# A change to a kernel

A Trainium2 kernel in raw Bass. Each change is traced through the code before it is run; then its result is given, and at the end why.

## The inputs

From the reference program:

~~~python
D_MODEL = 1024
BATCH = 1
SEQ = 256
DEPTH = 2
N_MIXERS = 4
D_FF = 2816
EPS = 1e-6
S5_GROUP = 16
S5_GROUPS = D_MODEL // S5_GROUP
S5_STATE = 64
DT_MIN = 1e-3
DT_MAX = 1e-1
CONV_W = 31
GM_CHUNK = 128
GM_E = 2 * D_MODEL
GM_HEADS = 8
HEAD_DIM = 64
AT_HEADS = D_MODEL // HEAD_DIM
PATTERNS = ((128, 1), (512, 4), (2048, 16))
N_PATTERNS = len(PATTERNS)
BLOCK = 128
NUM_BUCKETS = 32
MAX_DISTANCE = 2048
N_A_LAYERS = DEPTH // 2
N_B_LAYERS = DEPTH - N_A_LAYERS
ALPHA = (2.0 * DEPTH) ** 0.25
BETA = (8.0 * DEPTH) ** -0.25
LN_EPS = 1e-5
NEG_INF = -1e30
RET_HEADS = 4
RET_QK_DIM = D_MODEL // RET_HEADS
RET_V_DIM = 2 * D_MODEL // RET_HEADS
RET_CHUNK = 128
RET_IN = 2 * RET_HEADS * RET_QK_DIM + 2 * RET_HEADS * RET_V_DIM
NSA_HEADS = 16
NSA_GROUPS = 4
NSA_REP = NSA_HEADS // NSA_GROUPS
NSA_HEAD_DIM = D_MODEL // NSA_HEADS
N_BRANCH = 3
CMP_STRIDE = 16
CMP_LEN = 2 * CMP_STRIDE
CMP_HIDDEN = 256
SLC_BLOCK = 64
SLC_TOPK = 16
WINDOW = 512
Q_BLOCK = 128
PEER_HEADS = 8
def setup_inputs(seed=0):
    out = dict(first_inputs(seed))
    for name, value in second_inputs(seed + 1).items():
        if name != "x":
            out[name + "_2"] = value
    return out
def setup_inputs(seed=0):
    import zlib
    import numpy as np
    out = dict(_drawn_inputs(seed))
    spreads = {}
    factors = {'s5_a_re': 200.0,
     's5_b_glu': 8.0,
     'cv_b_in': 6.198,
     'cv_dw_b': 3.854,
     'cv_ln_b': 6.541,
     'cv_b_out': 4.499,
     'ada_b_2': 3.247,
     'kv_ada_b_2': 29.218,
     'cmp_pe_2': 8.0,
     'cmp_b1_2': 64.0,
     's5_a_im': 15.884,
     's5_log_dt': 15.933,
     's5_b_re': 23.762,
     's5_b_im': 24.406,
     's5_c_re': 23.658,
     's5_c_im': 24.693}
    for name, (base, spread) in spreads.items():
        noise = np.random.default_rng([zlib.crc32(name.encode()), seed]).standard_normal(out[name].shape)
        drawn = base * np.exp(spread * noise) if base else spread * noise
        out[name] = jnp.asarray(drawn.astype(out[name].dtype))
    for name, factor in factors.items():
        out[name] = (out[name] * factor).astype(out[name].dtype)
    return out
~~~

## The kernel

This version passes the check below. Parts that the changes do not touch are left out, as marked.

~~~python
# ... lines 1 to 4 stand in the diff
ALU = mybir.AluOpType
ACT = mybir.ActivationFunctionType
AX = mybir.AxisListType
F32 = mybir.dt.float32
F32R = mybir.dt.float32r
U32 = mybir.dt.uint32
I32 = mybir.dt.int32
P = 128
D = 1024
KC = D // P
T = 256
# ... lines 16 to 18 left out
RING = 4
# ... lines 20 to 25 left out
TAPS = 31
RH, RDK, RDV = 4, 256, 512
NG, NR, HD = 4, 4, 64
NH = NG * NR
CS, CL, CHID = 16, 32, 256
NCMP = T // CS - 1
# ... lines 32 to 38 stand in the diff
WARM, WARM_LN = 22, 24
# ... lines 40 to 46 stand in the diff
STEP = 4
NQ = T // STEP
MOD_BUFS = 4
# ... lines 50 to 66 left out
class Ring:
    def __init__(self, k, total):
# ... lines 69 to 71 left out
        self.lo_done = k.nc.alloc_semaphore("lo_done")
        self.used = k.nc.alloc_semaphore("used")
        self.early = k.nc.alloc_semaphore("early")
        self.issued = self.next = self.n_early = self.split_to = 0
    def take(self, n):
        first = self.next
        self.next += n
        return first
# ... lines 80 to 83 left out
    def wait_split(self, pe, n, half, i=0):
        pe.wait_ge(self.lo_done, 2 * n + half + 1 + 2 * RING * i)
    def wait_used(self, eng, n, more=0):
        eng.wait_ge(self.used, 2 * n + 2 + 2 * more)
    def split_hi(self, act, n, i=0, halves=(0, 1)):
        act.wait_ge(self.landed[n % RING], 16 * (n // RING + 1) + 16 * i)
        for half in halves:
            if not known(i) or n >= 2:
                act.wait_ge(self.used, 2 * n + half - HALVES + 1 + 2 * RING * i)
            act.activation(self.part(n, half, 0), self.raw(n, half), ACT.Copy).then_inc(self.hi_done, 1)
    def split_lo(self, v, n, i=0, halves=(0, 1)):
        for half in halves:
            v.wait_ge(self.hi_done, 2 * n + half + 1 + 2 * RING * i)
            v.tensor_tensor(self.part(n, half, 1), self.raw(n, half), self.part(n, half, 0).bitcast(F32),
                            ALU.subtract).then_inc(self.lo_done, 1)
    def lo_parts(self, eng, first, begin, end):
        if begin:
            eng.wait_ge(self.lo_done, 2 * (first + begin))
        def tile(f, j, i):
            self.split_lo(eng, first + begin + j, i)
        rounds(eng, end - begin, RING, tile)
    def stream(self, sp, early=(), late=()):
        for dst, src in early:
            sp.dma_start(dst, src).then_inc(self.early, 16)
            self.n_early += 16
        end = min(self.total, self.next + RING)
# ... lines 110 to 117 left out
        turns = (end - n - (2 * RING if late else 0)) // RING
# ... lines 119 to 123 left out
        for dst, src in late:
# ... lines 125 to 135 left out
def stage(k, names):
# ... lines 137 to 142 left out
        def _(pool):
            pool.drain()
    numbers = sorted(x.num for x in sems.values())
    begin = 0
    for at in range(1, len(numbers) + 1):
# ... lines 148 to 155 left out
        self.eng, self.sem, self.n = eng, sem, 0
# ... lines 157 to 164 left out
def known(v):
    return isinstance(v, int)
def rounds(eng, n, unroll, body):
# ... lines 168 to 174 left out
        first = full * unroll
    else:
        first = unroll
# ... lines 178 to 180 left out
    at = COLS[name]
    return k.cols[:, at + i:at + i + 1] if known(i) else k.cols[:, bass.ds(i + at, 1)]
def bc(ap, shape):
    return ap.broadcast_to(shape)
# ... lines 185 to 187 left out
        def _(sp):
            k.w.stream(sp)
        @block.tensor
        def _(pe):
            for c2 in range(KC // 2):
                for c in (2 * c2, 2 * c2 + 1):
                    for tt in range(TT):
                        at = (c % 2) * T + tt * P
                        last = pe.transpose(k.ps[:, 4 + c2, at:at + P], src[:, tt, c * P:(c + 1) * P], k.ident[:, :])
                last.then_inc(s["turned"], 1)
        two = lambda ap: ap.rearrange("p (c t) -> p c t", c=2)
        @block.scalar
        def _(act):
            for c2 in range(KC // 2):
                act.wait_ge(s["turned"], c2 + 1)
                act.activation(k.hT[:, 0, 2 * c2:2 * c2 + 2, :], two(k.ps[:, 4 + c2, :]), ACT.Copy).then_inc(s["hi"], 1)
        @block.vector
        def _(v):
            for c2 in range(KC // 2):
                v.wait_ge(s["hi"], c2 + 1)
                v.tensor_tensor(k.hT[:, 1, 2 * c2:2 * c2 + 2, :], two(k.ps[:, 4 + c2, :]),
                                k.hT[:, 0, 2 * c2:2 * c2 + 2, :].bitcast(F32), ALU.subtract)
def split_columns(k, src, n=KC):
    with stage(k, "hi") as (s, block):
        dst = [part(k, p, n, src.shape[2]) for p in range(2)]
        @block.sync
        def _(sp):
            k.w.stream(sp)
        @block.scalar
        def _(act):
            for h in range(2):
                c = slice(h * n // 2, (h + 1) * n // 2)
                act.activation(dst[0][:, c], src[:, c], ACT.Copy).then_inc(s["hi"], 1)
        @block.vector
        def _(v):
            for h in range(2):
                c = slice(h * n // 2, (h + 1) * n // 2)
                v.wait_ge(s["hi"], h + 1)
                v.tensor_tensor(dst[1][:, c], src[:, c], dst[0][:, c].bitcast(F32), ALU.subtract)
# ... lines 227 to 230 left out
        last = pe.matmul(out, a(x), b(y), start=start and x + y == 0, stop=stop and x == 1)
# ... lines 232 to 234 left out
        rows = out.rearrange("(a p) n -> p a n", p=P)
# ... lines 236 to 240 left out
        def _(sp):
            sp.dma_start(k.row[:, 0, :], k.dram["rows"][ROWS[ln_g]]).then_inc(s["g_in"], 16)
            sp.dma_start(k.row[:, 1, :], k.dram["rows"][ROWS[ln_b]]).then_inc(s["b_in"], 16)
            for n, (tt, cols) in enumerate(pieces):
                sp.wait_ge(s["finished"], n + 1)
                sp.dma_start(rows[:, tt, cols], k.x[:, tt, cols]).then_inc(s["out_done"], 16)
            sp.wait_ge(s["out_done"], 16 * len(pieces))
        @block.scalar
        def _(act):
            load_root_table(k, act)
            for tt in range(TT):
                act.wait_ge(s["moments"], tt + 1)
                act.activation(root(tt), aggr(tt)[:, 1:2], ACT.Sqrt, bias=k.eps[:, 2:3]).then_inc(s["rooted"], 1)
# ... lines 254 to 304 left out
        bank = (0, 1, 2, 2, 3, 3, 7, 7)
        turned = lambda kc: k.ps[:, bank[kc], (kc % 2) * T:(kc % 2) * T + T]
# ... lines 307 to 392 left out
        at = kc // 2 % 2 * T
# ... lines 394 to 403 left out
        half = lambda ap, h: ap[:, h * HALF:(h + 1) * HALF]
# ... lines 405 to 515 left out
    def __init__(self, k, src, other=None):
        self.k, self.src, self.other, self.more = k, src, other, None
    def enter(self, s, block, first, done):
        k, src, other = self.k, self.src, self.other
        @block.scalar
        def _(act):
            def gelu(kc):
                act.wait_ge(s["e_sum"], kc + 1)
                act.activation(src[:, kc, :], src[:, kc, :], ACT.Gelu_apprx_tanh).then_inc(s["e_func"], 1)
# ... lines 525 to 554 left out
def splitting(k, block, first, n, after=None, act_first=None, entry=None, ahead=0, beside=None):
# ... lines 556 to 596 left out
    half = quarter // 2
# ... lines 598 to 601 left out
        last = products(pe, out, lambda lo: k.w.part(n, half, lo)[:, q * P:(q + 1) * P],
                        lambda lo: k.hT[:, lo, kc, :], start=kc == 0, stop=kc == KC - 1)
# ... lines 604 to 606 left out
def column_product(k, pe, n, out, i=0, columns=None):
    for half in range(2):
# ... lines 609 to 616 left out
def paired_column_product(k, pe, n, out, i=0):
    for half in range(2):
        k.w.wait_split(pe, n, half, i)
        for q in range(KC // 2):
            kc = half * (KC // 2) + q
            hi, lo = (k.w.part(n, half, p)[:, q * P:(q + 1) * P] for p in range(2))
# ... lines 623 to 629 left out
def row_product(k, pe, n, out, lhsT, start, stop, i=0):
    for half in range(2):
        k.w.wait_split(pe, n, half, i)
        for tt in range(TT):
            last = products(pe, out(tt, half), lambda lo: lhsT(lo, tt), lambda lo: k.w.part(n, half, lo), start, stop)
        last.then_inc(k.w.used, 1)
def project_columns(k, n, evacuate, early=(), entry=None, ahead=0, finish=None):
    first = k.w.take(n)
    with stage(k, "stored " + (entry.sems if entry else "")) as (s, block):
# ... lines 639 to 641 left out
        def _(sp):
            k.w.stream(sp, early)
        @block.tensor
        def _(pe):
            def tile(f, j, i):
                if not known(f) or f >= 4:
                    pe.wait_ge(s["stored"], f - 3)
                column_product(k, pe, first + j, k.ps[:, 4 + j % 4, 0:T], i,
                               s["e_lo"] if entry and known(f) and f == 0 else None)
            rounds(pe, n, RING, tile)
# ... lines 652 to 660 left out
        beside = finished if finish else (lambda v, f: entry.rows(v, s, f)) if isinstance(entry, ModEntry) else None
        splitting(k, block, first, n, after, entry=entry, ahead=ahead, beside=beside)
def project_rows(k, groups=1, evacuate=None, start=True, stop=True, ahead=0, late=(), entry=None, beside=None):
    n = KC * groups
    first = k.w.take(n)
    with stage(k, "stored beside " + (entry.sems if entry else "")) as (s, block):
# ... lines 667 to 669 left out
        def _(sp):
            k.w.stream(sp, (), late)
# ... lines 672 to 689 left out
        splitting(k, block, first, n, after if evacuate else None, ahead=ahead, entry=entry,
                  beside=beside and (lambda v, f: beside(v, s["beside"], f)))
# ... lines 692 to 694 left out
        self.k, self.row, self.rows, self.n = k, first_row, rows, KC * rows
# ... lines 696 to 698 left out
        at = MOD_AT + D * (m % MOD_BUFS)
# ... lines 700 to 736 left out
class ModSums:
    def __init__(self, k, parts, kept, bank, norms, s):
        self.k, self.kept, self.bank, self.norms, self.s = k, kept, bank, norms, s
        self.rows = [(p.row + r, p.acc[r]) for p in parts for r in range(p.rows)]
        self.gates = [(n, row) for n, (row, acc) in enumerate(self.rows) if row in GATES]
        self.first = self.rows[0][0]
    def sums(self, pe, begin=0, end=None):
        k, n_rows = self.k, len(self.rows)
        end = n_rows if end is None else end
# ... lines 746 to 751 left out
    def turns(self, pe):
        k = self.k
        pe.wait_ge(self.s["m_out"], 2)
        for kc in range(KC):
            last = pe.transpose(k.ps[:, self.bank, kc * MOD_ROWS:(kc + 1) * MOD_ROWS], self.kept[:, kc * P:(kc + 1) * P],
                                k.ident[0:MOD_ROWS, 0:MOD_ROWS])
        last.then_inc(self.s["m_turned"], 1)
    def scalar(self, act, between=None):
        k = self.k
        for half in range(2):
# ... lines 762 to 765 left out
        for n, row in self.gates:
# ... lines 767 to 773 left out
    def stored(self, sp):
# ... lines 775 to 790 left out
            st.link(pool.tensor_tensor(gain, gain, of_ln("ln_g"), ALU.mult))
HELD_SEMS = "h_stored"
class HeldUps:
# ... lines 794 to 805 stand in the diff
    def scalar(self, act, begin, end):
        for f in range(begin, end):
# ... lines 808 to 853 stand in the diff
    first = k.w.take(n_tiles)
    steady = first + 2 * ups
    BODY = 4
    done = k.w.split_before(first)
# ... lines 858 to 864 stand in the diff
        def _(sp):
            k.w.stream(sp, early, late)
        def turns(i):
            return i * (BODY * per // RING)
        @block.tensor
        def _(pe):
            def up(f, bank, n, i):
                if not known(f) or f >= 4:
                    pe.wait_ge(s["summed" if paired else "multiplied"], f - 3)
# ... lines 874 to 878 left out
            def down(f, buf, n, i, start=False, stop=False):
                pe.wait_ge(s["gated"], f + 1)
                row_product(k, pe, n, lambda tt, half: k.ps[:, 2 * tt + half, :],
                            lambda lo, tt: k.gatedT[:, buf, lo, tt * P:(tt + 1) * P], start, stop, turns(i))
            def both(g, j, i):
# ... lines 884 to 889 stand in the diff
            for f in (items - 2, items - 1):
                down(f, f % 2, first + n_tiles - items + f, 0, stop=f == items - 1)
        def splits_beside(eng, split, post, work, done):
            at = 0
            def some(n):
                nonlocal at
                for _ in range(n):
                    if at >= done:
                        split(eng, first + at, 0)
                    work(eng, at, s)
# ... lines 900 to 908 stand in the diff
            for n in range(done, 2 * ups):
                split(eng, first + n, 0)
            post(0, 0)
# ... lines 912 to 922 stand in the diff
                close(items - 1, items - 1)
            for n in range(2):
                split(eng, first + n_tiles - 2 + n, 0)
        @block.scalar
        def _(act):
            def item(f, j):
                if known(f) and f == 0:
                    k.w.wait_used(act, first + ups - 1)
                elif known(f) and f == 1:
                    k.w.wait_used(act, first + 2 * ups - 1)
                else:
                    k.w.wait_used(act, steady + ups - 1 - 2 * per, f * per)
                if not known(f) or f >= 2:
                    act.wait_ge(s["gated"], f - 1)
                if paired:
                    act.activation(k.acted[:, j % 2, :], k.ps[:, 4 + j % 4, T:2 * T], ACT.Copy).then_inc(s["low_out"], 1)
                else:
                    act.activation(k.acted[:, j % 2, :], k.ps[:, 4 + j % 4, 0:T], func).then_inc(s["activated"], 1)
            def close(f, j):
                act.wait_ge(s["summed"], f + 1)
                act.activation(k.acted[:, j % 2, :], k.acted[:, j % 2, :], func).then_inc(s["activated"], 1)
# ... lines 944 to 951 left out
        def _(v):
            def add(f, j):
                v.wait_ge(s["low_out"], f + 1)
                v.tensor_tensor(k.acted[:, j % 2, :], k.acted[:, j % 2, :], k.ps[:, 4 + j % 4, 0:T], ALU.add).then_inc(s["summed"], 1)
            def item(f, j):
                v.wait_ge(s["activated"], f + 1)
                v.tensor_tensor(k.acted[:, j % 2, :], k.acted[:, j % 2, :], factor(f, j % 4), ALU.mult).then_inc(s["multiplied"], 1)
            if beside:
                splits_beside(v, k.w.split_lo, item, beside.vector, done)
            else:
                splits(v, k.w.split_lo, add if paired else item, done, item if paired else None)
            if ahead:
                k.w.split_lo(v, first + n_tiles)
        @block.gpsimd
# ... lines 966 to 971 stand in the diff
                                   ALU.subtract).then_inc(s["gated_hi"], 1)
                pool.wait_ge(s["gated_hi"], f + 1)
                pool.tensor_tensor(k.gatedT[:, j % 2, 1, :], k.acted[:, j % 2, :], k.gatedT[:, j % 2, 0, :].bitcast(F32),
                                   ALU.subtract).then_inc(s["gated"], 1)
# ... lines 976 to 978 left out
def ffn(k, i, j, entry, early=(), beside=None, ahead=1):
    gated_mlp(k, FF // P, 2, ACT.Silu, lambda f, b: k.ps[:, 4 + b, T:2 * T], early, beside=beside, entry=entry, ahead=ahead,
              late=row_loads(k, f"post{i}{2 * j}") if ahead else ())
# ... lines 982 to 985 left out
class ScanLayout:
    def __init__(self, k):
        big = k.big
        of_tiles = lambda at: big[:, at:at + 4096].rearrange("p (s m) -> p s m", s=ST)
        self.into = [of_tiles(2048 + 4096 * n) for n in range(2)]
        self.turned = [of_tiles(10240 + 4096 * n) for n in range(2)]
# ... lines 992 to 1000 left out
        acted = k.acted[:, :, :].rearrange("p b t -> p (b t)")
        self.skip = [acted, picks[:, 0:512]]
        self.mult = picks[:, 512:768]
        self.work = [big[:, 0:512], big[:, 512:1024], acted]
        self.z = [big[:, 1024:1536], big[:, 1536:2048]]
class ScanTables:
    sems = "bc_in dt_exp mag_exp red sines zeroed table summed placed"
    def __init__(self, k):
        big = k.big
        self.k, self.par, self.at = k, s5_par(k), ScanLayout(k)
# ... lines 1011 to 1052 left out
        for dst, at, h in self.places[b]:
# ... lines 1054 to 1062 left out
    def work(self, v, s):
        k, par, at = self.k, self.par, self.at
        st = Steps(v, s["table"])
        q = lambda n: par[:, n, :]
        tt = lambda o, a, b, op: st.link(v.tensor_tensor(q(o), q(a), q(b), op))
# ... lines 1068 to 1156 left out
        for n in range(6):
            m = 1 << n
            lo, hi = slice(0, m), slice(m, 2 * m)
# ... lines 1160 to 1186 left out
    at = ScanLayout(k)
    into, turned, outof, inner, chunks = at.into, at.turned, at.outof, at.inner, at.chunks
    cols_of = lambda name, n: k.cols[:, COLS[name]:COLS[name] + n]
    first = k.w.take(KC)
    entry = Entry(k, 1, True, 0.5)
# ... lines 1192 to 1195 left out
        def _(sp):
            k.w.stream(sp)
# ... lines 1198 to 1216 left out
        splitting(k, block, first, KC, after, entry=entry)
# ... lines 1218 to 1221 left out
        def _(act):
            act.wait_ge(s["stored"], KC)
            for n in range(0, 16, 2):
                act.wait_ge(s["g_turned"], n + 1)
                act.activation(*put(n), ACT.Copy).then_inc(s["g_act"], 1)
                act.activation(*moves(KC - 2)[n], ACT.Copy)
        @block.vector
        def _(v):
            v.wait_ge(s["stored"], KC)
            for n in range(1, 16, 2):
                v.wait_ge(s["g_turned"], n + 1)
                v.tensor_copy(*put(n)).then_inc(s["g_dve"], 1)
                v.tensor_copy(*moves(KC - 2)[n])
# ... lines 1235 to 1245 left out
    groups = ST // 4
    with stage(k, "v_ready v_read dve mult_ready zed by_sin s_real s_ready m_ready m_zeroed m_stored y_ready y_read") as (s, block):
        @block.sync
        def _(sp):
            k.w.stream(sp)
# ... lines 1251 to 1391 left out
    project_rows(k, ahead=1, late=row_loads(k, "post01"), entry=SplitEntry(k, yT))
# ... lines 1393 to 1396 left out
def conv(k, mods):
    big = k.big
# ... lines 1399 to 1415 left out
    entry = Entry(k, 4, True, 0.5)
    n_tiles = 2 * KC
    first = k.w.take(n_tiles)
    done = k.w.split_before(first)
    names = "stored zero_v zero_p gated_v gated_p tap_v product tap_p diagonal tap_t chunk_v chunk_p chunk_t mean_in centred squared_ var_in rooted inverse normed "
    with stage(k, names + Entry.sems + " " + MOD_SEMS) as (s, block):
# ... lines 1422 to 1425 left out
        def _(sp):
            k.w.stream(sp)
            mod.stored(sp)
# ... lines 1429 to 1434 left out
            pe.wait_ge(s["stored"], n_tiles)
# ... lines 1436 to 1460 left out
            def store(f):
                c, gate = f // 2, f % 2
                k.w.wait_used(act, first + f)
                act.activation((g if gate else a)[:, c, :], k.ps[:, 4 + f % 4, 0:T], ACT.Sigmoid if gate else ACT.Identity,
                               bias=col(k, "cv_b_in", c + KC * gate)).then_inc(s["stored"], 1)
# ... lines 1466 to 1568 left out
        def _(pool):
# ... lines 1570 to 1577 left out
            for m, c in enumerate(CONV_GPSIMD):
                acc = lambda p, m=m: sums_p[:, 2 * (m % 2) + p, :]
                for i in range(2, TAPS):
# ... lines 1581 to 1584 left out
                    dst = z[:, c, :] if i == TAPS - 1 else acc(i % 2)
# ... lines 1586 to 1591 left out
    project_rows(k, ahead=1, late=row_loads(k, "post11", "cv_b_out"), entry=SplitEntry(k, sq))
def retention(k, mods):
    big = k.big
# ... lines 1595 to 1601 left out
    half = view(22528, 4, T)
    project_columns(k, 16, lambda act, f, ps: act.activation(raw[:, f, :], ps, ACT.Copy),
                    [(dec, k.dram["decay"]), (rope, k.dram["rope"])], entry=ModEntry(k, N_RET, ln=False, coef=0.5))
    def store(act, g, tt, h, ps):
        cols = slice((g % 2) * 1024 + h * 512, (g % 2) * 1024 + h * 512 + 512)
        if g < 2:
            return act.activation(val[:, tt, cols], ps, ACT.Copy)
        return act.activation(gate[:, tt, cols], ps, ACT.Silu)
# ... lines 1610 to 1623 left out
    project_rows(k, 4, store, ahead=1, beside=rotate)
    retention_core(k, mods, qk, val, gate, dec)
def retention_core(k, mods, qk, val, gate, dec):
    big = k.big
# ... lines 1628 to 1631 left out
    first = k.w.take(n_tiles)
# ... lines 1633 to 1639 left out
    bank = lambda h, tt: 4 + 2 * (h % 2) + tt
    columns = lambda h, tt: out[:, tt, 512 * h:512 * h + 512]
    def turned(kc):
        return k.ps[:, bank(kc // 4, kc % 4 // 2), kc % 2 * T:kc % 2 * T + T]
    names = "scored decayed summed moments rooted inverted centred scaled turned hi lo dve " + MOD_SEMS
    with stage(k, names) as (s, block):
        mod = ModSums(k, mods, k.tmp[0:MOD_ROWS, 0, :], 0, (N_PEER1,), s)
        @block.sync
        def _(sp):
            k.w.stream(sp, (), ln_loads(k, 2, "00"))
            mod.stored(sp)
# ... lines 1651 to 1705 left out
        def _(act):
# ... lines 1707 to 1720 left out
            def weights(begin, end):
                for f in range(max(begin, done), end):
                    k.w.split_hi(act, first + f)
# ... lines 1724 to 1739 left out
        def _(pool):
            for f in range(done, 2):
                k.w.split_lo(pool, first + f)
            mod.gpsimd(pool)
            for f in range(2, n_tiles + 1):
                k.w.split_lo(pool, first + f)
        @block.vector
        def _(v):
# ... lines 1748 to 1751 left out
            def moments(h):
# ... lines 1753 to 1763 left out
                for tt in range(TT):
                    v.scalar_tensor_tensor(columns(h, tt), k.ps[:, bank(h, tt), :], aggr(h, tt)[:, 0:1],
                                           gate[:, tt, 512 * h:512 * h + 512], ALU.subtract, ALU.mult).then_inc(s["centred"], 1)
# ... lines 1767 to 1769 left out
            def columns_lo(h):
                for kc in range(4 * h, 4 * h + 4):
                    v.wait_ge(s["hi"], 2 * (kc // 2) + 2)
                    v.tensor_tensor(k.hT[:, 1, kc % KC, :], turned(kc), k.hT[:, 0, kc % KC, :].bitcast(F32),
                                    ALU.subtract).then_inc(s["lo"], 1)
            moments(0)
            moments(1)
            columns_lo(0)
            columns_lo(1)
            moments(2)
# ... lines 1780 to 1785 stand in the diff
    keys = big[:, 4096:6144].rearrange("p (c n) -> p c n", c=16)
    sc_ = big[:, 6144:10240].rearrange("p (t c n) -> p t c n", t=TT, c=16)
    comb = big[:, 10240:10240 + TT * PH * N_PAIRS].rearrange("p (r n) -> p r n", n=N_PAIRS)
# ... lines 1789 to 1803 left out
    W = big.rearrange("p (i t) -> p i t", i=PK)
    one1 = k.tmp[:, 0, :].rearrange("p (g q i) -> p g q i", g=2, q=4)
    one2 = k.tmp[:, 1, :].rearrange("p (g q i) -> p g q i", g=2, q=4)
# ... lines 1807 to 1822 stand in the diff
            for tt in range(TT):
                for g in range(4):
                    if tt:
                        pe.wait_ge(s["stored"], g + 1)
# ... lines 1827 to 1829 left out
                    last.then_inc(s["scored"], 1)
            beside.tensor(pe)
            pe.wait_ge(s["picked"], 1)
            for w in range(3):
# ... lines 1834 to 1839 stand in the diff
                if n == 4:
                    beside.scalar(act, 0, 1)
                act.wait_ge(s["scored"], n + 1)
                act.activation(sc_[:, n // 4, 4 * (n % 4):4 * (n % 4) + 4, :].rearrange("p c n -> p (c n)"),
                               k.ps[:, n % 4, :], ACT.Copy).then_inc(s["stored"], 1)
            beside.scalar(act, 1, HELD_EXP)
            act.wait_ge(s["maxed"], 1)
# ... lines 1847 to 1855 stand in the diff
                        v.wait_ge(s["stored"], stored + n // 4 + 1)
                    st.done(v.max(vo[:, 0:8], r))
                st.wait()
# ... lines 1859 to 1888 left out
            v.tensor_tensor(cvf, cvf, bc(sm[:, 0:16].unsqueeze(2), [P, TT * PH, PTOP]), ALU.subtract).then_inc(s["maxed"], 1)
# ... lines 1890 to 1908 left out
            select(1, ALU.is_equal, k.iota[:, 0:PTOP], lambda tt: sif[:, tt].rearrange("p (h c) n -> p c h n", c=2)[:, 1])
            st.wait()
            v.wait_ge(s["exped"], 1)
            st.link(v.tensor_reduce(sm[:, 16:32], cvf, AX.X, ALU.add))
# ... lines 1913 to 1949 stand in the diff
                last = eng.tensor_scalar(one2[:, g % 2, q, :], src, pick_at(1, t), pick_at(2, t), ALU.is_equal, ALU.mult)
            return last
        @block.vector
        def _(v):
            def weigh(g):
# ... lines 1955 to 1967 stand in the diff
                t4 = k.pickT[:, 0, STEP * g:STEP * g + STEP]
                v.tensor_tensor(one1[:, g % 2], bc(iota.unsqueeze(1), [P, STEP, P]), bc(t4.unsqueeze(2), [P, STEP, P]),
                                ALU.is_equal).then_inc(s["first"], 1)
                second(v, iota, g, ON_VECTOR).then_inc(s["second_v"], 1)
# ... lines 1972 to 1983 stand in the diff
                second(pool, k.iota[:, :], g, on_gpsimd(g)).then_inc(s["second_p"], 1)
                if g % 4 in (1, 2) and g // 4 + 1 < EXTRA:
                    k.w.split_lo(pool, extra + g // 4 + 1, 0, (g % 4 - 1,))
        @block.tensor
        def _(pe):
            for g in range(groups):
                e = g // 4
                pe.wait_ge(s["second_v"], g + 1)
                pe.wait_ge(s["second_p"], g + 1)
                pe.wait_ge(s["second_a"], with_scalar(g))
                if g >= 4:
                    pe.wait_ge(s["weighted"], g - 3)
                for q in range(STEP):
                    last = pe.matmul(k.ps[:, g % 4, q * P:(q + 1) * P], one2[:, g % 2, q, :], one1[:, g % 2, q, :],
                                     start=True, stop=True)
                last.then_inc(s["scattered"], 1)
# ... lines 2000 to 2017 stand in the diff
                for q in on_scalar(g):
                    act.activation(one2[:, g % 2, q, :], k.iota[:, :], ACT.Abs, bias=negated_at(0, g * STEP + q)).then_inc(s["far"], 1)
                if g >= 2:
                    store(g - 2)
                act.wait_ge(s["far"], with_scalar(g))
                for q in on_scalar(g):
                    t = g * STEP + q
# ... lines 2025 to 2040 stand in the diff
    big = k.big
    kvs = big[:, 0:2048].rearrange("p (c t) -> p c t", c=8)
# ... lines 2043 to 2053 left out
    project_columns(k, 16, keep, entry=ModEntry(k, N_KV, more=(N_NSA, other_columns(k))), ahead=1)
    first = k.w.take(4)
    with stage(k, "blocked") as (s, block):
        @block.sync
        def _(sp):
            k.w.stream(sp)
# ... lines 2060 to 2073 left out
        splitting(k, block, first, 4, after, ahead=1)
        @block.vector
        def _(v):
            for c in range(2):
                for m in range(16):
                    v.tensor_scalar(blk[:, c, m, :].rearrange("p (g n) -> p g n", g=NG),
                                    kvs[:, 4 * c:4 * c + 4, 2 * m:2 * m + CS * (NCMP - 1) + 1:CS],
                                    col(k, "cmp_pe", 16 * c + m), None, ALU.add).then_inc(s["blocked"], 1)
    first = k.w.take(8)
# ... lines 2083 to 2088 left out
        def _(sp):
            sp.dma_start(w2k, k.dram["cmp_w2k"]).then_inc(s["w2_in"], 16)
            sp.dma_start(w2v, k.dram["cmp_w2v"]).then_inc(s["w2_in"], 16)
            k.w.stream(sp)
# ... lines 2093 to 2160 left out
def nsa(k):
    big = k.big
# ... lines 2163 to 2180 left out
    first = k.w.take(1)
    gate = lambda qt: gates[:, qt, :].rearrange("p (h b) -> p b h", b=3)
    items = [(qt, h) for qt in (1, 0) for h in range(NH)]
    n_items = len(items)
    wide = lambda qt: P * (qt + 1)
    rows = lambda h: slice(64 * (h % 2), 64 * (h % 2) + 64)
# ... lines 2187 to 2189 left out
    split = k.w.split_before(first)
# ... lines 2191 to 2194 left out
        def _(sp):
            k.w.stream(sp)
# ... lines 2197 to 2388 left out
    project_rows(k, ahead=1, late=ln_loads(k, 10, "10"), entry=SplitEntry(k, oT))
# ... lines 2390 to 2401 left out
        k.big_t = sb("big", [P, PK * T])
        k.big = k.big_t[:, :]
        k.ident = sb("ident", [P, P])
        k.iota = sb("iota", [P, P])
        k.acted = sb("acted", [P, 2, T])
        k.gatedT = sb("gatedT", [P, 2, 2, T], F32R)
        k.pickT = sb("pickT", [P, 3, T])
# ... lines 2409 to 2415 left out
        k.ps = ctx.enter_context(nc.psum_tensor("ps", [P, 8, 512], F32))
        k.row = k.big[:, 24576:26624].rearrange("p (a n) -> p a n", a=2)
# ... lines 2418 to 2425 left out
            def _(act):
                par = s5_par(k)
                for n in (A_RE, A_IM, DT):
                    act.dma_start(par[:, n, :], dram["s5_par"][n]).then_inc(s["par_in"], 16)
                act.wait_ge(s["in_"], 64)
                act.activation(k.c_act[:, :], k.cols[:, COLS["c"]:COLS["c"] + KC], ACT.Silu)
                act.wait_ge(s["par_in"], 48)
# ... lines 2433 to 2443 left out
            def _(pool):
                pool.memset(ScanLayout(k).turned[1], 0.0)
                pool.memset(ScanLayout(k).outof[0][:, 0:ST // 2, :], 0.0)
            @block.sync
            def _(sp):
                sp.dma_start(k.x[:, :, :], k.dram["x_in"].rearrange("(a p) n -> p a n", p=P)).then_inc(s["in_"], 16)
                sp.dma_start(k.cols[:, :], k.dram["cols_in"]).then_inc(s["in_"], 16)
                sp.dma_start(k.ident[:, :], k.dram["ident_in"]).then_inc(s["in_"], 16)
                sp.dma_start(k.iota[:, :], k.dram["iota_in"]).then_inc(s["in_"], 16)
                k.w.stream(sp)
                sp.wait_ge(s["in_"], 64)
# ... lines 2455 to 2498 left out
    both = column_tiles(a["cv_w_in"][0])
# ... lines 2500 to 2529 left out
    rows = [a["norm_post"].reshape(6, D), a["cv_b_out"].reshape(1, D)]
# ... lines 2531 to 2533 left out
    rows = np.concatenate(rows)
# ... lines 2535 to 2580 left out
~~~

## The check

Each version is built for the chip and then run in the instruction-level simulator with its race detector on. The run must end, and the outputs must be finite and agree with the reference within bounds. A version can fail by a data race, a semaphore race, a deadlock, NaN or inf, wrong values, a read of memory that it has not written, or a refusal by the build. The simulator fills memory that was never written with NaN and refuses most reads of bytes that still belong to an earlier tile. The race detector takes semaphore waits and drains, with what follows from them, as order. Queue order serves between TensorE's matmuls and transposes, except in the row-tile case below; on another engine it does not order a compute instruction's write after an earlier compute instruction's read, whatever the distance. It also counts as data races, when nothing orders them, two engines on one PSUM bank and 32-partition quadrant, reads included; two matmuls from different row tiles of one tiling mode into one bank and quadrant; and two Pool instructions in which different Q7 cores both read or both write the same 16 partitions, the cores being counted from each operand's start partition. A wait on an engine's compute instruction covers its earlier compute instructions. Most reads of SBUF or PSUM bytes last written under another tensor's name are refused, padding included.

## Change 1, to the kernel above

~~~diff
--- before.py
+++ after.py
@@ -1,4 +1,4 @@
-from contextlib import ExitStack, contextmanager
+from contextlib import ExitStack, contextmanager, nullcontext
 import numpy as np
 import concourse.bass as bass
 from concourse import mybir
@@ -32,7 +32,7 @@
 PH, PK, PTOP = 8, 128, 16
 ON_VECTOR, ON_GPSIMD, ON_SCALAR = (0, 1), (2,), (3,)
 HELD = 40
-EXTRA = 16
+EXTRA = 17
 KEPT = HELD + EXTRA
 PAIRS = ((0, 1, 16), (1, 2, 8), (3, 2, 4), (5, 3, 2), (8, 8, 1))
 N_PAIRS = sum(na * nb for _, na, nb in PAIRS)
@@ -40,7 +40,6 @@
 GATES = (2, 5, 10, 13)
 N_RET, N_PEER0, N_KV, N_NSA, N_PEER1 = range(5)
 NORMS = ((1, 0, None), (4, 3, 0), (7, 6, 1), (9, 8, 1), (12, 11, 2))
-HELD_POOL = 36
 HELD_EXP = 28
 STATE, GH = 64, 16
 ST = D // GH * STATE // P
@@ -794,12 +793,15 @@
     def __init__(self, k, n, func, dst, bank, s):
         self.k, self.n, self.func, self.dst, self.bank, self.s = k, n, func, dst, bank, s
         self.first = k.w.take(n)
-    def tensor(self, pe):
+    def tensor(self, pe, last=False):
         def item(f, j, i):
             if not known(f) or f >= 2:
                 pe.wait_ge(self.s["h_stored"], f - 1)
             column_product(self.k, pe, self.first + j, self.k.ps[:, self.bank + j % 2, 0:T], i)
-        rounds(pe, self.n, RING, item)
+        if not last:
+            rounds(pe, self.n - 1, RING, item)
+        else:
+            item(self.n - 1, (self.n - 1) % RING, (self.n - 1) // RING)
     def store(self, act, f):
         self.k.w.wait_used(act, self.first + f)
         act.activation(self.dst[:, f, :], self.k.ps[:, self.bank + f % 2, 0:T], self.func).then_inc(self.s["h_stored"], 1)
@@ -808,46 +810,51 @@
             self.k.w.split_hi(act, self.first + f)
             if f >= 1:
                 self.store(act, f - 1)
-        if end == self.n:
-            self.store(act, self.n - 1)
     def lo_parts(self, eng, begin, end):
         self.k.w.lo_parts(eng, self.first, begin, end)
-def held_downs(k, items, src):
+def held_downs(k, items, src, s, block, lo_in_order, summed, ready, gelus, weights):
     first = k.w.take(items)
-    with stage(k, "gated_hi gated") as (s, block):
-        @block.sync
-        def _(sp):
-            k.w.stream(sp)
-        @block.tensor
-        def _(pe):
-            def item(f, j, i):
-                pe.wait_ge(s["gated"], f + 1)
-                row_product(k, pe, first + j, lambda tt, half: k.ps[:, 2 * tt + half, :],
-                            lambda lo, tt: k.gatedT[:, j % 2, lo, tt * P:(tt + 1) * P], known(f) and f == 0, False, i)
-            rounds(pe, items, RING, item)
-        @block.scalar
-        def _(act):
-            def item(f, j, i):
-                k.w.split_hi(act, first + j, i)
-            rounds(act, items, RING, item)
-        @block.vector
-        def _(v):
-            def item(f, j, i):
-                k.w.split_lo(v, first + j, i)
-            rounds(v, items, RING, item)
-        @block.gpsimd
-        def _(pool):
-            def item(f, j):
-                if f >= 2:
-                    k.w.wait_used(pool, first + f - 2)
-                a = src(f)
-                pool.tensor_tensor(k.gatedT[:, j % 2, 0, :], a, bc(k.iota[:, 0:1], [P, T]), ALU.subtract).then_inc(s["gated_hi"], 1)
-                pool.wait_ge(s["gated_hi"], f + 1)
-                pool.tensor_tensor(k.gatedT[:, j % 2, 1, :], a, k.gatedT[:, j % 2, 0, :].bitcast(F32),
-                                   ALU.subtract).then_inc(s["gated"], 1)
-            for f in range(items):
-                item(f, f % 2)
-def gated_mlp(k, items, ups, func, factor, early=(), start=True, beside=None, entry=None, ahead=0, late=()):
+    @block.sync
+    def _(sp):
+        k.w.stream(sp)
+    @block.tensor
+    def _(pe):
+        def item(f, j, i):
+            if known(f) and f == 0:
+                summed(pe)
+            pe.wait_ge(s["held"], f + 1)
+            row_product(k, pe, first + j, lambda tt, half: k.ps[:, 2 * tt + half, :],
+                        lambda lo, tt: k.gatedT[:, j % 2, lo, tt * P:(tt + 1) * P], known(f) and f == 0, False, i)
+        rounds(pe, items, RING, item)
+    @block.scalar
+    def _(act):
+        def item(f, j, i):
+            if known(f):
+                gelus(act, f)
+            k.w.split_hi(act, first + j, i)
+        rounds(act, items, RING, item)
+    @block.vector
+    def _(v):
+        def item(f, j, i):
+            k.w.split_lo(v, first + j, i)
+            if known(f):
+                weights(v, f)
+        lo_in_order(v)
+        rounds(v, items, RING, item)
+    @block.gpsimd
+    def _(pool):
+        def item(f, j):
+            if f >= 2:
+                k.w.wait_used(pool, first + f - 2)
+            ready(pool, f)
+            a = src(f)
+            pool.tensor_tensor(k.gatedT[:, j % 2, 0, :], a, bc(k.iota[:, 0:1], [P, T]), ALU.subtract).then_inc(s["held_hi"], 1)
+            pool.wait_ge(s["held_hi"], f + 1)
+            pool.tensor_tensor(k.gatedT[:, j % 2, 1, :], a, k.gatedT[:, j % 2, 0, :].bitcast(F32),
+                               ALU.subtract).then_inc(s["held"], 1)
+        for f in range(items):
+            item(f, f % 2)
+def gated_mlp(k, items, ups, func, factor, early=(), start=True, beside=None, entry=None, ahead=0, late=(), within=None, ready=None):
     paired = ups == 1
     per = ups + 1
     n_tiles = per * items
@@ -858,7 +865,7 @@
     done_hi = max(done, 2) if entry else done
     k.w.split_to = first + n_tiles + ahead
     names = ["activated multiplied gated_hi gated" + (" low_out summed" if paired else "")] + [x.sems for x in (beside, entry) if x]
-    with stage(k, " ".join(names)) as (s, block):
+    with (nullcontext(within) if within else stage(k, " ".join(names))) as (s, block):
         if entry:
             entry.enter(s, block, first, done)
         @block.sync
@@ -884,6 +891,8 @@
                 n = steady + j * per
                 up(g + 2, (j + 2) % 4, n, i)
                 down(g, j % 2, n + ups, i, start=start and known(g) and g == 0)
+            if ready:
+                ready(pe)
             up(0, 0, first, 0)
             up(1, 1, first + ups, 0)
             rounds(pe, items - 2, BODY, both)
@@ -900,9 +909,10 @@
                     at += 1
             some(2 * ups)
             post(0, 0)
+            some(1)
             for g in range(items - 2):
                 post(g + 1, (g + 1) % BODY)
-                some(per)
+                some(per - 1 if g == 0 else per)
             post(items - 1, (items - 1) % BODY)
             some(2)
         def splits(eng, split, post, done, close=None):
@@ -912,11 +922,16 @@
             if close:
                 close(0, 0)
             def one(g, j, i):
+                early = known(g) and g == 0
+                if early:
+                    split(eng, steady, 0)
                 post(g + 1, j + 1)
-                for u in range(per):
+                if not early:
+                    split(eng, steady + j * per, turns(i))
+                if close:
+                    close(g + 1, j + 1)
+                for u in range(1, per):
                     split(eng, steady + j * per + u, turns(i))
-                    if close and u == 0:
-                        close(g + 1, j + 1)
             rounds(eng, items - 2, BODY, one)
             post(items - 1, items - 1)
             if close:
@@ -966,6 +981,8 @@
         def _(pool):
             def item(f, j, i):
                 pool.wait_ge(s["multiplied"], f + 1)
+                if known(f) and f == 0 and within:
+                    k.w.wait_used(pool, first - 1)
                 if not known(f) or f >= 2:
                     k.w.wait_used(pool, steady + per - 1 - 2 * per, f * per)
                 pool.tensor_tensor(k.gatedT[:, j % 2, 0, :], k.acted[:, j % 2, :], bc(k.iota[:, 0:1], [P, T]),
@@ -1780,6 +1797,9 @@
             moments(3)
             columns_lo(2)
             columns_lo(3)
+PEER_SEMS = ("scored stored dve maxed exped picked turned picks_in " + HELD_SEMS +
+             " placed first second_v second_p second_a far scattered act_stored weighted extra_done extra_gelu extra_weighted"
+             " held_hi held activated multiplied gated_hi gated low_out summed")
 def peer(k, layer, norm, late, ahead):
     big = k.big
     qT = big[:, 0:4096].rearrange("p (c t) -> p c t", c=16)
@@ -1807,16 +1827,16 @@
     func = ACT.Gelu_apprx_tanh
     project_columns(k, 16, lambda act, f, ps: act.activation(qT[:, f, :], ps, ACT.Copy),
                     [(keys, k.dram["peer_keys"][layer])], entry=ModEntry(k, norm))
-    with stage(k, "scored stored dve maxed exped picked turned " + HELD_SEMS) as (s, block):
+    iota = k.ps[:, 7, T:T + P]
+    with stage(k, PEER_SEMS) as (s, block):
         beside = HeldUps(k, HELD, func, W[:, PK - HELD:, :], 6, s)
-        extra = k.w.take(1)
+        extra = k.w.take(EXTRA)
         @block.sync
         def _(sp):
             k.w.stream(sp)
         @block.gpsimd
         def _(pool):
-            beside.lo_parts(pool, 0, HELD_POOL)
-            pool.wait_ge(k.w.lo_done, 2 * (beside.first + HELD))
+            beside.lo_parts(pool, 0, HELD)
             k.w.split_lo(pool, extra)
         @block.tensor
         def _(pe):
@@ -1834,6 +1854,7 @@
                 for tt in range(TT):
                     last = pe.transpose(k.ps[:, w, tt * P:(tt + 1) * P], pick[:, w, tt, :], k.ident[:, :])
             last.then_inc(s["turned"], 1)
+            beside.tensor(pe, True)
         @block.scalar
         def _(act):
             for n in range(8):
@@ -1847,9 +1868,11 @@
             act.activation(cv, cv, ACT.Exp).then_inc(s["exped"], 1)
             beside.scalar(act, HELD_EXP, HELD)
             k.w.split_hi(act, extra)
+            beside.store(act, HELD - 1)
         @block.vector
         def _(v):
             st = Steps(v, s["dve"])
+            v.tensor_copy(iota, k.iota[:, :]).then_inc(s["placed"], 1)
             def best16(rows, stored=None):
                 for n, (r, vo, io) in enumerate(rows):
                     if stored is not None and n % 4 == 0:
@@ -1913,37 +1936,42 @@
             st.link(v.reciprocal(sm[:, 16:32], sm[:, 16:32]))
             v.tensor_tensor(pick[:, 2].rearrange("p t (h n) -> p (t h) n", h=PH), cvf,
                             bc(sm[:, 16:32].unsqueeze(2), [P, TT * PH, PTOP]), ALU.mult).then_inc(s["picked"], 1)
-            beside.lo_parts(v, HELD_POOL, HELD)
             v.wait_ge(s["turned"], 1)
-            v.tensor_copy(k.pickT[:, :, :], k.ps[:, 0:3, 0:T])
-            v.tensor_scalar(k.acted[:, :, :], k.ps[:, 1:3, 0:T], -1.0, None, ALU.mult)
-    groups = T // 4
-    def pick_at(row, t):
-        return k.pickT[:, row, t:t + 1] if known(t) else k.pickT[:, row, bass.ds(t, 1)]
-    def negated_at(row, t):
-        return k.acted[:, row, t:t + 1] if known(t) else k.acted[:, row, bass.ds(t, 1)]
-    def tokens(g, rows):
-        return W[:, rows, STEP * g:STEP * g + STEP]
-    def whole_from(e):
-        return min(groups, STEP * e + 5)
-    def unheld(g):
-        return PK - HELD - sum(whole_from(e) <= g for e in range(EXTRA))
-    def on_gpsimd(g):
-        return (2, 3) if g % 4 == 0 else (2,)
-    def on_scalar(g):
-        return () if g % 4 == 0 else (3,)
-    def with_scalar(g):
-        return sum(len(on_scalar(n)) for n in range(g + 1))
-    k.w.take(EXTRA - 1)
-    with stage(k, "placed first second_v second_p second_a far scattered act_stored weighted extra_done extra_gelu extra_weighted") as (s, block):
-        iota = k.ps[:, 7, 0:P]
+            v.tensor_copy(k.pickT[:, :, :], k.ps[:, 0:3, 0:T]).then_inc(s["picks_in"], 1)
+            v.tensor_scalar(k.acted[:, :, :], k.ps[:, 1:3, 0:T], -1.0, None, ALU.mult).then_inc(s["picks_in"], 1)
+        groups = T // 4
+        def pick_at(row, t):
+            return k.pickT[:, row, t:t + 1] if known(t) else k.pickT[:, row, bass.ds(t, 1)]
+        def negated_at(row, t):
+            return k.acted[:, row, t:t + 1] if known(t) else k.acted[:, row, bass.ds(t, 1)]
+        def tokens(g, rows):
+            return W[:, rows, STEP * g:STEP * g + STEP]
+        def whole_from(e):
+            return min(groups, STEP * e + 5)
+        def unheld(g):
+            return PK - HELD - sum(whole_from(e) <= g for e in range(EXTRA))
+        def on_gpsimd(g):
+            return (2, 3) if g % 4 == 0 else (2,)
+        def on_scalar(g):
+            return () if g % 4 == 0 else (3,)
+        def with_scalar(g):
+            return sum(len(on_scalar(n)) for n in range(g + 1))
         def bank(e):
             return k.ps[:, 4 + e % 3, 0:T]
         def scattered(g):
             return k.ps[:, g % 4, :].rearrange("p (q i) -> p i q", q=STEP)
-        @block.sync
-        def _(sp):
-            k.w.stream(sp)
+        def gelu(act, e):
+            k.w.wait_used(act, extra + e)
+            at = STEP * whole_from(e)
+            last = act.activation(bank(e)[:, 0:at], bank(e)[:, 0:at], func)
+            if at < T:
+                last = act.activation(W[:, PK - HELD - 1 - e, at:], bank(e)[:, at:], func)
+            last.then_inc(s["extra_gelu"], 1)
+        def weigh_extra(v, e):
+            v.wait_ge(s["extra_gelu"], e + 1)
+            v.wait_ge(s["act_stored"], whole_from(e))
+            dst = W[:, PK - HELD - 1 - e, 0:STEP * whole_from(e)]
+            v.tensor_tensor(dst, dst, bank(e)[:, 0:STEP * whole_from(e)], ALU.mult).then_inc(s["extra_weighted"], 1)
         def second(eng, src, g, qs):
             for q in qs:
                 t = g * STEP + q
@@ -1955,13 +1983,8 @@
                 v.wait_ge(s["act_stored"], g + 1)
                 dst = tokens(g, slice(unheld(g), PK))
                 v.tensor_tensor(dst, dst, scattered(g)[:, unheld(g):, :], ALU.mult).then_inc(s["weighted"], 1)
-            def weigh_extra(e):
-                v.wait_ge(s["extra_gelu"], e + 1)
-                v.wait_ge(s["act_stored"], whole_from(e))
-                dst = W[:, PK - HELD - 1 - e, 0:STEP * whole_from(e)]
-                v.tensor_tensor(dst, dst, bank(e)[:, 0:STEP * whole_from(e)], ALU.mult).then_inc(s["extra_weighted"], 1)
-            v.tensor_copy(iota, k.iota[:, :]).then_inc(s["placed"], 1)
             v.wait_ge(s["placed"], 1)
+            v.wait_ge(s["picks_in"], 2)
             for g in range(groups):
                 if g >= 2:
                     v.wait_ge(s["scattered"], g - 1)
@@ -1972,12 +1995,12 @@
                 if g >= 2:
                     weigh(g - 2)
                 if g >= 7 and g % 4 == 3:
-                    weigh_extra((g - 7) // 4)
+                    weigh_extra(v, (g - 7) // 4)
             for g in (groups - 2, groups - 1):
                 weigh(g)
-            weigh_extra(EXTRA - 1)
         @block.gpsimd
         def _(pool):
+            pool.wait_ge(s["picks_in"], 1)
             for g in range(groups):
                 if g >= 2:
                     pool.wait_ge(s["scattered"], g - 1)
@@ -2000,18 +2023,15 @@
                 if g % 4 == 0 and e >= 3:
                     pe.wait_ge(s["extra_weighted"], e - 2)
                 column_quarter(k, pe, extra + e, bank(e), g % 4)
+            pe.wait_ge(s["extra_weighted"], EXTRA - 3)
+            for quarter in range(4):
+                column_quarter(k, pe, extra + EXTRA - 1, bank(EXTRA - 1), quarter)
         @block.scalar
         def _(act):
             def store(g):
                 act.wait_ge(s["scattered"], g + 1)
                 act.activation(tokens(g, slice(0, unheld(g))), scattered(g)[:, 0:unheld(g), :], ACT.Copy).then_inc(s["act_stored"], 1)
-            def gelu(e):
-                k.w.wait_used(act, extra + e)
-                at = STEP * whole_from(e)
-                last = act.activation(bank(e)[:, 0:at], bank(e)[:, 0:at], func)
-                if at < T:
-                    last = act.activation(W[:, PK - HELD - 1 - e, at:], bank(e)[:, at:], func)
-                last.then_inc(s["extra_gelu"], 1)
+            act.wait_ge(s["picks_in"], 2)
             for g in range(groups):
                 if g >= 2:
                     act.wait_ge(s["scattered"], g - 1)
@@ -2025,16 +2045,35 @@
                     act.activation(one2[:, g % 2, q, :], one2[:, g % 2, q, :], ACT.Relu, bias=pick_at(2, t),
                                    scale=negated_at(1, t)).then_inc(s["second_a"], 1)
                 if g >= 6 and g % 4 == 2:
-                    gelu(g // 4 - 1)
+                    gelu(act, g // 4 - 1)
                 if g % 4 in (0, 1) and g // 4 + 1 < EXTRA:
                     k.w.split_hi(act, extra + g // 4 + 1, 0, (g % 4,))
             for g in (groups - 2, groups - 1):
                 store(g)
-            gelu(EXTRA - 1)
-    def weight(f, b):
-        return W[:, f, :] if known(f) else big[:, bass.ds(f * T, T)]
-    held_downs(k, KEPT, lambda f: weight(f + PK - HELD if f < HELD else f - HELD + PK - KEPT, 0))
-    gated_mlp(k, PK - KEPT, 1, func, weight, start=False, ahead=ahead, late=late)
+            gelu(act, EXTRA - 2)
+        def weight(f, b):
+            return W[:, f, :] if known(f) else big[:, bass.ds(f * T, T)]
+        def held_row(f):
+            return weight(f + PK - HELD if f < HELD else f - HELD + PK - KEPT, 0)
+        def last_gelu(act, f):
+            if f == 1:
+                gelu(act, EXTRA - 1)
+        def last_weights(v, f):
+            if f < 2:
+                weigh_extra(v, EXTRA - 2 + f)
+        def lo_in_order(v):
+            v.wait_ge(k.w.lo_done, 2 * (extra + EXTRA))
+        def scatter_read(pe):
+            pe.wait_ge(s["weighted"], groups)
+        def row_ready(pool, f):
+            if f == 0:
+                pool.wait_ge(s["weighted"], groups)
+            if f == HELD:
+                pool.wait_ge(s["extra_weighted"], EXTRA)
+        def extras_read(pe):
+            pe.wait_ge(s["extra_weighted"], EXTRA)
+        held_downs(k, KEPT, held_row, s, block, lo_in_order, scatter_read, row_ready, last_gelu, last_weights)
+        gated_mlp(k, PK - KEPT, 1, func, weight, start=False, ahead=ahead, late=late, within=(s, block), ready=extras_read)
 def other_columns(k):
     return k.big[:, 18432:20480].rearrange("p (c t) -> p c t", c=KC)
 def shared_kv(k):
~~~

### Trace

1. The hunks, in order.
- Import of `nullcontext`.
- `EXTRA` 16 → 17, so `KEPT` = 57 and `PK - KEPT` = 71.
- `HELD_POOL` removed.
- `HeldUps.tensor`: tiles 0..38 in one call, tile 39 in a second; banks 6 and 7, columns `0:T`.
- `HeldUps.scalar` loses its closing store. `held_downs` joins the caller's stage with `held_hi`, `held` and five hooks; banks 0..3, `gatedT`.
- `gated_mlp` takes `within`, `ready`; `ready(pe)` precedes `up(0, ...)`.
- `splits_beside` and `splits` move one split ahead of `post(1)`.
- Pool in `gated_mlp` gains `wait_used(pool, first - 1)`.
- `PEER_SEMS` merges four stages into one.
- `iota` moves to `k.ps[:, 7, T:T + P]`; Pool makes all 40 lo parts; `take(EXTRA)`.
- TensorE runs tile 39 after the pick transposes; ScalarE stores it after `split_hi(act, extra)`.
- VectorE writes `iota` at the head of the stage; `picks_in` is new.
- `gelu`, `weigh_extra` hoisted; extra tile 16 added on `bank(16)`; hooks for the tail.

2. The moved write of `iota`. VectorE issues `v.tensor_copy(iota, k.iota[:, :]).then_inc(s["placed"], 1)` as its first instruction in the stage: an fp32 write to bank 7, columns 256..383, all four quadrants. The operand is legal. `HeldUps(k, HELD, func, ..., 6, s)` writes `k.ps[:, self.bank + j % 2, 0:T]`: f = 0 bank 6, f = 1 bank 7, f = 2 bank 6. Is the matmul for f = 1 ordered against the copy?
- TensorE before f = 1 waits on `stored` (ScalarE) and, through `wait_split`, on `lo_done`, now raised by Pool in `beside.lo_parts(pool, 0, HELD)`.
- Pool's `split_lo` waits on `hi_done` (ScalarE).
- ScalarE waits on `scored` (TensorE), `landed`, `used`. Its first wait on a VectorE semaphore is `act.wait_ge(s["maxed"], 1)`, after `beside.scalar(act, 1, HELD_EXP)`, by which time tiles up to 26 are stored.
- The only wait on `placed` is `v.wait_ge(s["placed"], 1)`, on VectorE.

In the other direction the copy has no wait ahead of it. Lines 1827 to 1829 and the waits inside `stream` are left out. In the printed lines nothing links the copy to the matmuls of f = 1 or to `store(act, 1)`, which reads bank 7. The Trainium skill, "PSUM — Partial Sum Buffer", states that two engines collide on one bank and quadrant even at different columns, and the check counts the same. Moving `iota` to `T:T + P` keeps the bytes apart but not the bank. This is an unordered pair on bank 7.

3. Tile 39 against the reads of `iota`. `item(self.n - 1, 39 % 4, 39 // 4)` has j = 3, i = 9, bank 6 + 1 = 7. It issues after `last.then_inc(s["turned"], 1)`. VectorE waits `turned` ≥ 1, makes two copies (`picks_in` = 2), waits `placed` ≥ 1 and `picks_in` ≥ 2, and enters g = 0:
- `v.tensor_tensor(one1[:, g % 2], bc(iota.unsqueeze(1), ...), ...)` and `second(v, iota, g, ON_VECTOR)` read bank 7.
- `v.wait_ge(s["scattered"], g - 1)` exists only for g ≥ 2.

`turned` covers TensorE only up to the transposes; tile 39 comes later. Do the matmuls of tile 39 wait for these reads? They wait `h_stored` ≥ 38 and `lo_done`, neither downstream of g = 0. `beside.store(act, HELD - 1)` reads bank 7 after `wait_used`, and VectorE never waits `h_stored`. In the old code a stage boundary lay between the held tiles and the group loop, and it is gone. For g = 0 and 1 VectorE's reads are unordered with TensorE's write and ScalarE's read of bank 7. From g = 2, `scattered` ≥ 1 follows tile 39 in TensorE's queue, and `second_a` reaches VectorE through `scattered` ≥ 2 at g = 3. A second conflict.

4. Can the first part stall? Pool's lo parts 28..39 need `hi_done` issued after the Exp, which needs `maxed`; VectorE reaches `maxed` waiting only on `stored` in the printed lines. TensorE f = 38 waits `h_stored` ≥ 37, given by `store(36)` inside `scalar` at f = 37. `store(38)` follows `split_hi(39)`. `split_hi(act, extra)` precedes `store(39)`; the constant `HALVES` is left out, so its `used` threshold cannot be formed. No cycle shows.

5. Banks 0..2 and `picks_in`. The transposes write banks 0..2; the first VectorE copy reads all three, the second banks 1 and 2. Scatter g = 0 writes bank 0 after `second_v` ≥ 1, which follows those copies on VectorE. Pool reads `pickT` after `picks_in` ≥ 1, the first increment being the `pickT` copy; ScalarE reads `acted` and `pickT` after ≥ 2. One engine raises the semaphore, in order. Closed.

6. Extra tiles with 17. `whole_from(0)` = 5, `whole_from(14)` = 61, `whole_from(15)` = `whole_from(16)` = 64, so `unheld(63)` = 88 − 15 = 73 and rows 72, 71 are stored by `store(g)` for every g. The loop runs `gelu` for e = 0..14 (g = 6..62) and `weigh_extra` for e = 0..14 (g = 7..63). Tile 16 is split at g = 60, 61 (hi) and 61, 62 (lo), since 16 < 17. `bank(16)` = 4 + 1 = 5, last used by e = 13; `pe.wait_ge(s["extra_weighted"], EXTRA - 3)` asks 14, which covers e = 13. `bank(2)` = 6 is first written at g = 8, after `second_a` waits that cover `store(38)`. `gelu(15)` closes the loop, `gelu(16)` runs at f = 1, `weigh_extra` 15 and 16 at f = 0, 1; totals are 17 and 17.

7. `held_downs`. `summed(pe)` waits `weighted` ≥ 64 before banks 0..3 are rewritten; `weigh(63)` follows `act_stored` ≥ 64, so both readers are done. `held_row(0)` = row 88, weighed by then (`row_ready`, f = 0). `held_row(40)` = row 71, `held_row(56)` = row 87, behind `extra_weighted` ≥ 17. `lo_in_order` hands `lo_done` from Pool to VectorE at 2·(extra + 17). Whether f = 0, 1 are `known` depends on `rounds`, whose lines are left out.

8. `gated_mlp` within the stage. `extras_read` guards banks 4..6; bank 7 is first written by f = 3, after `extra_weighted` ≥ 17 has covered all `iota` reads. `wait_used(pool, first - 1)` covers TensorE's last read of `gatedT` in `held_downs`. ScalarE's write of `acted` follows its reads of `negated_at` through `second_a`, the scatter matmuls and `wait_used`. The reorder in `splits` keeps the count: for g = 0 one early split plus `range(1, per)`, for later g one plus `range(1, per)`. `splits_beside` keeps 1 + (per − 1). `close(1)` on ScalarE waits `summed` ≥ 2, which VectorE gives at `post(1)` after `split_lo(steady)`, whose hi part is already issued. The waits resolve.

9. Weighing. No operand or space fault appears, and the counts in steps 4 to 8 balance, so the build should pass and no hang is traced. Two unordered uses of bank 7 remain. The earlier is the `iota` copy against held tile 1 in the first `peer` call, which an unseen wait could still order. The later, `iota` reads at g = 0, 1 against tile 39, has no ordering path in the printed code, on any schedule. The forecast is a data race reported as a PSUM bank conflict on bank 7.

Verdict before the run: it fails with a data race (chance of passing: 10 in 100).

### Result

The version failed with a data race.

~~~text
PsumBankConflict: PSUM bank conflict (core 0): PE WRITE(ps) and the earlier DVE WRITE(ps) both use PSUM bank 7, partitions 0-31, and nothing orders them: the earlier instruction is DVE instruction #1614 and engine PE is only synchronized with DVE instructions through #1613.
Prior Instruction I-15969 : DVE TensorCopy out=[dt.float32@ps_set+3840:[[4096, 128], [1, 128]]] in=[dt.float32@iota_set:[[128, 128], [1, 128]]]  update:S[placed_16]++1
Current Instruction I-15327 :  PE Matmult wait:S[lo_done]>=787 out=[dt.float32@ps_set+3584:[[4096, 128], [1, 256]]] in=[dt.float32r@hT_set:[[4096, 128], [1, 256]], dt.float32r@parts_set+2048:[[4096, 128], [1, 128]]] start_tensor_calc=True stop_tensor_calc=False tile_size=(128, 128) tile_position=(0, 0) 
~~~

## Trying a fix

Step 2 found this: DVE #1614 is the `placed` copy on bank 7, and the PE Matmult (`lo_done` >= 787) is synchronized only through #1613. Step 3's `iota` reads against tile 39 need the same cure: copy only after `h_stored` reaches `HELD`, on VectorE.

~~~diff
--- before.py
+++ after.py
@@ -1873,5 +1873,4 @@
         def _(v):
             st = Steps(v, s["dve"])
-            v.tensor_copy(iota, k.iota[:, :]).then_inc(s["placed"], 1)
             def best16(rows, stored=None):
                 for n, (r, vo, io) in enumerate(rows):
@@ -1984,4 +1983,6 @@
                 dst = tokens(g, slice(unheld(g), PK))
                 v.tensor_tensor(dst, dst, scattered(g)[:, unheld(g):, :], ALU.mult).then_inc(s["weighted"], 1)
+            v.wait_ge(s["h_stored"], HELD)
+            v.tensor_copy(iota, k.iota[:, :]).then_inc(s["placed"], 1)
             v.wait_ge(s["placed"], 1)
             v.wait_ge(s["picks_in"], 2)
~~~

Forty `h_stored` increments cover every held matmul and every ScalarE read of bank 7, so the copy and all `iota` reads follow them. Tile 39 and `store(39)` need only work that VectorE has already released, so no cycle arises. TensorE's next bank 7 write still follows `extra_weighted` 17. The merged stage may hide another race in `stream`, `rounds` or buffer reuse, whose lines are partly left out; that is the main risk. Chance of passing: 77 in 100.

The patched version passed the check.

The run confirms that the patched version passes the simulator check; it was not run on a chip. The patch cures the fault: the wait on `h_stored` puts the copy, and with it all `iota` reads, behind every held tile's use of bank 7. It gives up the early write and the overlap of tile 39 with VectorE's first groups, but keeps that tile beside the two copies after `turned`. No run tested the conflict of step 3 alone.

## Why change 1 failed

The rule comes from the message and from the Trainium skill, "PSUM — Partial Sum Buffer": two engines must be ordered per bank and quadrant, whatever the columns. Before the change the copy stood in a later stage, after all held tiles were stored, so the stage boundary ordered it.

The hazard is real on a chip: that page reports `PSUM_COLLISION` and mostly dropped VectorE writes when such accesses overlap in time; whether this pair overlaps was not run.

The trace in hindsight. Step 2 decided it. It rested partly on left-out lines, and step 9 allowed that "an unseen wait could still order" the pair; the message shows that none does. The conflict of step 3 was never reported, since the run failed earlier, so it stands as not run alone; the patched version orders it through the wait for all `HELD` stores. Steps 4 and 7 rested on the unseen `HALVES` and `rounds`; the patched version keeps those lines and ran to its end in the simulator.

To carry over. When stages are merged or an access to PSUM is moved, list every use of that bank and quadrant by the other engines in the merged stage, and find the waits or drains that order each pair. Separate columns in one bank and quadrant do not count as separation.
